# A change to a kernel

A Trainium2 kernel in raw Bass. Each change is traced through the code before it is run; then its result is given, and at the end why.

## The inputs

From the reference program:

~~~python
D_MODEL = 1024
BATCH = 1
SEQ = 128
DEPTH = 2
DEC_BATCH = 1
DEC_SEQ = 256
PAST_LEN = 128
GRID_W = 64
N_MIX = (DEPTH + 1) // 2
N_CONV = DEPTH // 2
MLA_HEADS = 8
MLA_NOPE = 64
MLA_ROPE = 32
MLA_V = 64
Q_LORA = 384
KV_LORA = 256
ROPE_BASE = 10000.0
Q_BLOCK = 128
RET_HEADS = 8
RET_DK = 64
RET_DV = 64
RET_CHUNK = 128
EVEN_SPLITS = (Q_LORA, KV_LORA, MLA_ROPE, RET_HEADS * RET_DK, RET_HEADS * RET_DK,
               RET_HEADS * RET_DV, RET_HEADS * RET_DV)
IN_EVEN = sum(EVEN_SPLITS)
MIX_WIDTH = MLA_HEADS * MLA_V + RET_HEADS * RET_DV
CONV_W = 3
D_FF = 2816
N_EXPERTS = 8
TOP_K = 2
D_FF_EXPERT = 2816
ALPHA = (2.0 * DEPTH) ** 0.25
BETA = (8.0 * DEPTH) ** -0.25
kernel_name = 'hybrid_mla_retention_shortconv_diffusion_step'
~~~

The reference program's inputs, by name, type and shape:

~~~text
x_prompt: float32 [1, 128, 1024]
x_sample: float32 [1, 256, 1024]
c: float32 [1, 1024]
cache_ckv: float32 [1, 1, 128, 256]
cache_kpe: float32 [1, 1, 128, 32]
state_ret_fwd: float32 [1, 1, 8, 64, 64]
state_ret_bwd: float32 [1, 1, 8, 64, 64]
c_ctx: float32 [1024]
w_mod: float32 [2, 1024, 6144]
b_mod: float32 [2, 6144]
ln_g: float32 [2, 2, 1024]
ln_b: float32 [2, 2, 1024]
w_in_mix: float32 [1, 1024, 2720]
q_a_gain: float32 [1, 384]
kv_a_gain: float32 [1, 256]
w_q_b: float32 [1, 384, 768]
w_kv_b: float32 [1, 256, 1024]
ret_decay_fwd: float32 [1, 8]
ret_decay_bwd: float32 [1, 8]
w_out_mix: float32 [1, 1024, 1024]
w_in_conv: float32 [1, 1024, 3072]
conv_w: float32 [1, 3, 1024]
w_out_conv: float32 [1, 1024, 1024]
ffn_gate: float32 [1, 1024, 2816]
ffn_up: float32 [1, 1024, 2816]
ffn_down: float32 [1, 2816, 1024]
router_w: float32 [1, 1024, 8]
router_b: float32 [1, 8]
exp_gate: float32 [1, 8, 1024, 2816]
exp_up: float32 [1, 8, 1024, 2816]
exp_down: float32 [1, 8, 2816, 1024]
~~~

## The kernel

This version passes the check below. Parts that the changes do not touch are left out, as marked.

~~~python
from contextlib import ExitStack
import numpy as np
import concourse.bass as bass
from concourse import mybir
from concourse.bass import ds
F32 = mybir.dt.float32
F32R = mybir.dt.float32r
I32 = mybir.dt.int32
ALU = mybir.AluOpType
ACT = mybir.ActivationFunctionType
AX = mybir.AxisListType.X
P = 128
D = 1024
KD = D // P
TILES = 3
T_ALL = TILES * P
PAST = 128
Q_LORA, KV_LORA, ROPE, NOPE, HEADS, DV = 384, 256, 32, 64, 8, 64
HD = HEADS * DV
KQ, KKV = Q_LORA // P, KV_LORA // P
IN_EVEN = Q_LORA + KV_LORA + ROPE + 4 * HD
FF = 2816
N_EXP = 8
GRID_W = 64
ALPHA = (2.0 * 2) ** 0.25
# ... lines 26 to 28 left out
C_Q, C_KV, C_PE = 0, Q_LORA, Q_LORA + KV_LORA
C_RQ = C_PE + ROPE
C_RK, C_RV, C_RG = C_RQ + HD, C_RQ + 2 * HD, C_RQ + 3 * HD
PROJ_CHUNKS = [(0, 512), (512, C_RQ - 512), (C_RQ, 512), (C_RK, 512), (C_RV, 512), (C_RG, 512)]
UNIT = 2048
RAW = 3
SPLIT = 3
AHEAD = 2
PAIR = 256
PAIRS = FF // PAIR
PHASE_PAIRS = [range(0, 6), range(6, PAIRS)]
PHASE_DOWN = [[2] * len(p) for p in PHASE_PAIRS]
FFN_UNITS = 3 * PAIRS
GATHER_AT = FFN_UNITS - 5
MOD_CHUNKS = [(layer, v, h) for layer in (0, 1) for v in range(6) for h in (0, 1)]
MOD_FIRST = [0, 1, 2, 3]
MOD_AFTER_PROJ = [[4, 5], [6], [7, 8], [9, 12], [13, 14], [15]]
MOD_IN_FFN = [10, 11]
MOD_AFTER_CONV = [[16, 17], [18, 19], [20], [21]]
MOD_LAST = [22, 23]
MOD_ORDER = (MOD_FIRST + sum(MOD_AFTER_PROJ, []) + MOD_IN_FFN + sum(MOD_AFTER_CONV, []) + MOD_LAST)
MOD_POSTS = [sum(2 if MOD_CHUNKS[g][1] % 3 == 2 else 1 for g in MOD_ORDER[:i]) for i in range(len(MOD_ORDER) + 1)]
GATE_PLACE = [MOD_ORDER.index(g) for g in (4, 10, 16, 22)]
FFN_PHASE0 = 2 * len(PHASE_PAIRS[0]) + len(PHASE_DOWN[0])
def _stream():
    out, at = [], {}
    def add(name, n, key=None):
        at[name if key is None else (name, key)] = len(out)
        out.extend((name, key, i) for i in range(n))
# ... lines 58 to 61 left out
    for c, (_, width) in enumerate(PROJ_CHUNKS):
# ... lines 63 to 74 left out
STREAM, AT = _stream()
U_MOE = len(STREAM)
U_KV, U_QA, U_QB, U_OUT0, U_OUT1 = (AT[x] for x in ("kv", "qa", "qb", "out0", "out1"))
assert FFN_UNITS % RAW == 0 and FFN_UNITS % SPLIT == 0
def dense_unit(u):
# ... lines 80 to 86 stand in the diff
    row, col = i[:, None], i[None, :]
    parts = {}
# ... lines 89 to 116 left out
    at, cols = 0, {}
    for k, v in parts.items():
        cols[k] = (at, at + v.shape[1])
# ... lines 120 to 124 left out
def weight_unit(w, n, expert=None):
# ... lines 126 to 150 stand in the diff
    name, key, i = STREAM[n]
    if name == "mod":
        layer, v, half = MOD_CHUNKS[key]
        return chunk(w["w_mod"][layer], (2 * v + half) * 512, 512, 4 * i, 4)
    if name == "proj":
# ... lines 156 to 162 stand in the diff
        return chunk(w["w_q_b"][0], HD, HEADS * ROPE, 0, KQ)
    if name == "ffn":
# ... lines 165 to 186 stand in the diff
        sems = {}
        def sem(name):
            if name not in sems:
                sems[name] = ctx.enter_context(nc.semaphore(name))
            return sems[name]
        KB = 1024
# ... lines 193 to 202 left out
        def place(name, shape, dtype, where, offset=0):
# ... lines 204 to 207 left out
        raw = own("raw", [P, RAW, UNIT])
        w_hi = own("w_hi", [P, SPLIT, UNIT], F32R)
        w_lo = own("w_lo", [P, SPLIT, UNIT], F32R)
        X = own("X", [P, TILES, D])
        R_H, R_G, R_P, R_Y = region(24 * KB), region(24 * KB), region(36 * KB), region(12 * KB)
        R_S = region(9 * KB)
        const = own("const", [P, CONST.shape[1]])
        gate_bc = own("gate_bc", [P, 2, D])
# ... lines 216 to 230 left out
        hT = [place(f"hT_{x}", [P, KD, T_ALL], F32R, R_H, o * KB) for x, o in (("hi", 0), ("lo", 12))]
# ... lines 232 to 241 left out
        H_tok = [place(f"H_{x}", [P, TILES, D], F32R, R_H, o * KB) for x, o in (("hi", 0), ("lo", 12))]
# ... lines 243 to 271 left out
        rt = place("rt", [P, 12, TILES, N_EXP], F32, R_P, 24 * KB)
        mix = [place(f"mix_{x}", [P, TILES, HD], F32, R_Y, o * KB) for x, o in (("att", 0), ("ret", 6))]
        Y = place("Y", [P, TILES, D], F32, R_Y)
# ... lines 275 to 277 left out
        y_last = [gT[0][:, 4 * x:4 * x + 4, P:T_ALL] for x in (0, 1)]
# ... lines 279 to 288 left out
        selT = place("selT", [P, 3, T_ALL], F32R, R_S, 4608)
        rank_tab = place("rank_tab", [P, 2, P], F32, R_P, 28 * KB)
# ... lines 291 to 300 left out
        ps = ctx.enter_context(nc.psum_tensor("ps", [P, 8, 512], F32))
        block = ctx.enter_context(nc.Block())
        def val(k, per, e):
# ... lines 304 to 318 stand in the diff
                while done[0] < min(n + AHEAD + 1, U_MOE + AHEAD + 1):
# ... lines 320 to 322 left out
        def split_in_loop(eng, one, u, e):
# ... lines 324 to 326 left out
            else:
                with eng.If(e < N_EXP - 1):
                    one(eng, U_MOE + u + AHEAD, e)
# ... lines 330 to 336 stand in the diff
        def product3(out, a, b, start, stop, lanes=1):
            nc.tensor.matmul(out, a[0], b[0], start=start, stop=False)
            nc.tensor.matmul(out, a[0], b[1], start=False, stop=False)
            return nc.tensor.matmul(out, a[1], b[0], start=False, stop=stop)
        def mod_sums(g):
            return m4_last[:, MOD_LAST.index(g), :] if g in MOD_LAST else m4[:, :]
        ckv_dst, kpe_dst = outs[2], outs[3]
# ... lines 344 to 359 stand in the diff
            rows(8, 8, 0, t["c"].rearrange("b (r n) -> (b r) n", n=P))
            rows(R_QG, 3, 0, t["q_a_gain"].rearrange("b (r n) -> (b r) n", n=P))
# ... lines 362 to 373 left out
            for i in range(TILES):
                sp.wait_ge(sem(f"y_ready{i}"), 1)
                dst = outs[0][0] if i == 0 else outs[1][0, (i - 1) * P:i * P, :]
# ... lines 377 to 384 left out
        def _(pool):
            step = [0]
            def chain(ins):
                step[0] += 1
                ins.then_inc(sem("pool_step"), 1)
                pool.wait_ge(sem("pool_step"), step[0])
            def get(dst, src, name):
                pool.dma_start(dst, src).then_inc(sem(name), 16)
# ... lines 393 to 434 left out
            for k in range(4):
                layer, sub = k // 2, k % 2
                if k == 0:
                    pool.wait_ge(sem("mix_ready"), TILES)
# ... lines 439 to 444 stand in the diff
                for j, name in enumerate(("ln_g", "ln_b")):
                    get((last_rows if k == 3 else ln_rows)[:, j, :], t[name][layer, sub].unsqueeze(0).broadcast_to([P, D]), "ln_rows_in")
                if k < 3:
                    nl, nv = ((0, 5), (1, 2), (1, 5))[k]
                    pool.wait_ge(sem("post_done"), MOD_POSTS[GATE_PLACE[k] + 2])
                    get(gate_bias[:, :], t["b_mod"][nl][nv * D:(nv + 1) * D].unsqueeze(0).broadcast_to([P, D]), "gbias_in")
                for i in range(TILES):
                    if k == 3 and i == 2:
# ... lines 453 to 455 left out
                        pool.tensor_tensor(X[:, 0, :], X[:, 0, :], last_rows[:, 1, :], ALU.add).then_inc(sem("y_ready0"), 1)
                    pool.wait_ge(sem("ln_var"), TILES * k + i + 1)
                    pool.tensor_tensor(mv[:, i, 3:4], mv[:, i, 2:3], cst("mhalf")[:, 0:1], ALU.pow).then_inc(sem("ln_pow"), 1)
                if k < 3:
                    pool.wait_ge(sem("xT_ready"), 2 * TILES * (k + 2))
                    pool.wait_ge(sem("ln_rows_in"), 32 * (k + 1))
# ... lines 462 to 473 stand in the diff
            mm = nc.tensor.matmul
            pending = []
            def mod_products(g):
# ... lines 477 to 479 left out
                for half in (0, 1):
                    w = Weights(pe, AT["mod", g] + half)
                    for k in range(4):
                        kc, cols = 4 * half + k, slice(k * 512, (k + 1) * 512)
# ... lines 484 to 497 stand in the diff
                           start=True, stop=True).then_inc(sem("post_ready"), 1)
                else:
                    for k in range(4):
                        last = mm(ps[:, 7, 2 * k:2 * k + 2], m4[:, k * P:(k + 1) * P], cst("selcol"),
                                  start=True, stop=True)
                    last.then_inc(sem("post_ready"), 1)
            def modulations(chunks, flush=False):
                for g in chunks:
                    if pending:
                        mod_post(pending.pop())
                    mod_products(g)
# ... lines 509 to 516 stand in the diff
                        for j in range(4):
                            kc = 4 * half + j
                            last = nc.tensor.transpose(ps[:, 2 * i + half, j * P:(j + 1) * P],
                                                       X[:, i, kc * P:(kc + 1) * P], ident)
                        last.then_inc(sem("xT_ready"), 1)
            def input_ready(k, i, half):
                pe.wait_ge(sem("hT_ready"), 2 * TILES * k + 2 * i + half + 1)
# ... lines 524 to 559 left out
            pe.wait_ge(sem("post_done"), MOD_POSTS[MOD_ORDER.index(10)])
# ... lines 561 to 748 left out
            def down(src, widths, unit, acc, tiles, first, last_phase, ready, e=None, by_tile=False):
                k = 0
                for u, nk in enumerate(widths):
# ... lines 752 to 756 left out
                    for i, kk in sorted(order) if tiled else order:
                        for half in (0, 1):
                            cols = slice(kk * D + half * 512, kk * D + half * 512 + 512)
# ... lines 760 to 769 left out
            def ready_mix(k):
# ... lines 771 to 775 left out
                elif k == 0:
# ... lines 777 to 784 stand in the diff
                acc = (lambda i, half: 2 + half) if single else all_banks
                def turn_prod(c):
                    pe.wait_ge(sem("prod_ready"), val(pairs0 + c + 1, per, e))
                    prev = c - 1 if tiles == 3 else c - 2
                    if pairs0 + prev >= 0 and prev >= 0:
                        pe.wait_ge(sem("pT_lo"), val(pairs0 + prev + 1, per, e))
# ... lines 791 to 797 left out
                for phase in (0, 1):
                    pairs = PHASE_PAIRS[phase]
                    waiting = None
                    for c in pairs:
# ... lines 802 to 815 stand in the diff
                            after_unit(u)
                            u += 1
                        waiting = c
                    if not single:
                        pe.wait_ge(sem("prod_ready"), val(pairs0 + waiting + 1, per, e))
# ... lines 821 to 831 left out
            def dense_phase(phase):
                if phase == 0:
# ... lines 834 to 840 stand in the diff
            for f in range(4):
                for third in range(3):
                    w = Weights(pe, AT["conv", f] + third)
                    for j in (0, 1):
                        if f:
                            pe.wait_ge(sem(("conv_c_in", "z_ready", "by_ready")[third]), 2 * (f - 1) + j + 1)
                        for k in range(KD):
                            cols = slice(k * 256 + j * P, k * 256 + (j + 1) * P)
# ... lines 849 to 856 left out
            def ready_conv(k):
                if k == 0:
                    pe.wait_ge(sem("by_lo"), KD)
            for g in MOD_LAST:
# ... lines 861 to 891 stand in the diff
            def gather(g, bank):
                pe.wait_ge(sem("sel_ready"), g + 1)
                for half in (0, 1):
                    cols = slice(half * 512, half * 512 + 512)
# ... lines 896 to 914 left out
                    pe.wait_ge(sem("yst_lo"), q + 1)
# ... lines 916 to 987 left out
        def _(act):
            split = splitter(lambda n: act_split(act, n))
            step = [0]
            def chain(ins):
                step[0] += 1
                ins.then_inc(sem("act_step"), 1)
                act.wait_ge(sem("act_step"), step[0])
# ... lines 995 to 1029 left out
            act.wait_ge(sem("post_done"), MOD_POSTS[len(MOD_FIRST)])
# ... lines 1031 to 1143 left out
            def ffn(unit, tiles, e, splits, after_phase):
                pairs0 = 0 if e is None else PAIRS
                per = None if e is None else PAIRS
                def hidden_hi(c):
                    act.wait_ge(sem("pT_turned"), val(pairs0 + c + 1, per, e))
                    k = 2 * (c - PHASE_PAIRS[0 if c < 6 else 1][0])
                    for i in range(tiles):
                        b = (7 if i == 2 else 6) if tiles == 3 else 6 + c % 2
                        o = (i % 2) * PAIR
                        last = nc.scalar.copy(prodT[0][:, k:k + 2, i * P:(i + 1) * P],
                                              ps[:, b, o:o + PAIR].rearrange("p (j n) -> p j n", j=2))
                    last.then_inc(sem("pT_hi"), 1)
                u = 0
                for phase in (0, 1):
                    waiting = None
                    for c in PHASE_PAIRS[phase]:
                        for half in (0, 1):
                            splits(u)
                            u += 1
                            if half == 0 and waiting is not None:
                                hidden_hi(waiting)
                        waiting = c
                        act.wait_ge(sem("w_used"), val(unit(u - 1) + 1, FFN_UNITS, e))
                        for i in range(tiles):
                            b = (c + phase) % 2 * tiles + i
                            last = nc.scalar.activation(prod[:, i, :], ps[:, b, 0:PAIR], ACT.Silu)
                        last.then_inc(sem("sg_ready"), 1)
                    for d_ in range(len(PHASE_DOWN[phase])):
                        splits(u)
                        u += 1
                        if d_ == 0:
                            hidden_hi(waiting)
                    after_phase(phase, u)
# ... lines 1177 to 1180 left out
            for f in range(4):
                for third in range(3):
                    unit = AT["conv", f] + third
                    split(unit)
                    for j in (0, 1):
# ... lines 1186 to 1194 left out
                        if third == 2:
                            act.wait_ge(sem("by_ready"), 2 * f + j + 1)
                            nc.scalar.copy(byT[0][:, 2 * f + j, :], conv_y[:, j, :]).then_inc(sem("by_hi"), 1)
# ... lines 1198 to 1203 left out
            modulate(3, 6, 7, dst=hfT)
# ... lines 1205 to 1211 stand in the diff
            def rows_in(g, bank, rows):
# ... lines 1213 to 1271 left out
        def _(dve):
# ... lines 1273 to 1275 left out
            stt = nc.vector.scalar_tensor_tensor
            def chain(ins):
# ... lines 1278 to 1290 stand in the diff
                else:
                    dve.wait_ge(sem("post_ready"), posts + 1)
                    bcol = (cols0[:, R_BMOD:R_BMOD + 48] if layer == 0 else cols1[:, 0:48])
                    b = bcol[:, v * KD + 4 * half:v * KD + 4 * half + 4].unsqueeze(2).broadcast_to([P, 4, 2])
                    src = ps[:, 7, 0:8].rearrange("p (k c) -> p k c", c=2)
                    slot = 4 * layer + 2 * (v // 3) + v % 3
                    stt(mod_col[:, slot, 4 * half:4 * half + 4, :], src, float(v % 3), b, ALU.add, ALU.add).then_inc(sem("post_done"), 1)
# ... lines 1298 to 1310 left out
                dve.wait_ge(sem("post_done"), posts)
# ... lines 1312 to 1315 left out
            def input_lo(norm, i):
                for half in (0, 1):
                    n = 2 * i + half
                    part = (slice(None), slice(4 * half, 4 * half + 4), slice(i * P, (i + 1) * P))
                    dve.wait_ge(sem("hT_hi"), 2 * TILES * norm + n + 1)
                    tt(hT[1][part], hf[:, n % 2, :, :], hT[0][part].bitcast(F32), ALU.subtract).then_inc(sem("hT_ready"), 1)
            def layer_norm(k, summed, ready):
                halves = lambda ap: ap.rearrange("p (a n) -> p a n", a=2)
                def weigh(i):
                    ready(i)
                    s, y, g = summed(i), halves(Y[:, i, :]), halves(gate_bc[:, min(i, 1), :])
                    chain(tt(y, s, g, ALU.mult))
# ... lines 1328 to 1334 stand in the diff
                    ts(mv[:, i, 2:3], mv[:, i, 1:2], LN_EPS, None, ALU.add).then_inc(sem("ln_var"), 1)
                def normalise(i):
                    dve.wait_ge(sem("ln_pow"), TILES * k + i + 1)
                    ts(X[:, i, :], X[:, i, :], mv[:, i, 0:1], mv[:, i, 3:4], ALU.subtract, ALU.mult).then_inc(sem("x_ready"), 1)
                def follow(i):
                    if k < 2:
                        input_lo(k + 1, i)
                    elif k == 3 and i:
                        dve.wait_ge(sem("x_ready"), TILES * k + i + 1)
                        dve.wait_ge(sem("ln_rows_in"), 32 * (k + 1))
                        chain(tt(X[:, i, :], X[:, i, :], last_rows[:, 0, :], ALU.mult))
                        tt(X[:, i, :], X[:, i, :], last_rows[:, 1, :], ALU.add).then_inc(sem(f"y_ready{i}"), 1)
                weigh(0), moments(0)
                weigh(1), normalise(0), moments(1), follow(0)
                weigh(2), normalise(1), moments(2), follow(1)
                normalise(2), follow(2)
            def sums_ready(k, last_unit):
                def wait(i):
                    if i < TILES - 1:
                        dve.wait_ge(sem("acc_out"), (TILES - 1) * k + i + 1)
                    else:
                        dve.wait_ge(sem("w_used"), last_unit + 1)
                return wait
# ... lines 1358 to 1552 left out
            def dense_phase(phase, u):
                if phase == 0:
                    dve.wait_ge(sem("w_used"), dense_unit(u - 1) + 1)
                    for i in range(TILES):
                        last = nc.vector.tensor_copy(Y[:, i, :].rearrange("p (a n) -> p a n", a=2), acc(i))
# ... lines 1558 to 1569 stand in the diff
                last = nc.vector.memset(zz[:, :, a:a + 1], 0.0)
                chain(last)
            cw = lambda tap, k: cols0[:, R_CONVW + tap * KD + k:R_CONVW + tap * KD + k + 1]
            for f in range(4):
                for third in range(3):
                    unit = AT["conv", f] + third
                    split(unit)
                    for j in (0, 1):
# ... lines 1578 to 1596 left out
                        elif third == 2:
# ... lines 1598 to 1603 left out
                            tt(byT[1][:, k, :], conv_y[:, j, :], byT[0][:, k, :].bitcast(F32), ALU.subtract).then_inc(sem("by_lo"), 1)
# ... lines 1605 to 1607 left out
            for g in MOD_LAST:
                split(AT["mod", g])
                split(AT["mod", g] + 1)
            for u in range(4):
# ... lines 1612 to 1619 stand in the diff
            R = lambda j: rt[:, j, :, :]
            per_tile = lambda ap: ap.unsqueeze(2).broadcast_to([P, TILES, N_EXP])
# ... lines 1622 to 1634 left out
            tt(R(0), R(3), R(5), ALU.add).then_inc(sem("chosen"), 1)
            dve.wait_ge(sem("chosen"), 1)
            tt(small[:, 0:TILES], m2, m1, ALU.subtract).then_inc(sem("chosen_max"), 1)
# ... lines 1638 to 1644 stand in the diff
            chain(ts(w1, ex, 1.0, None, ALU.add))
            chain(nc.vector.reciprocal(w1, w1))
            chain(tt(ex, ex, w1, ALU.mult))
            chain(tt(R(3), R(3), per_tile(w1), ALU.mult))
            chain(tt(R(5), R(5), per_tile(ex), ALU.mult))
# ... lines 1650 to 1664 stand in the diff
            ones = sums[0][:, :, N_EXP + 1:2 * N_EXP + 1]
# ... lines 1666 to 1668 left out
            for j, shift in enumerate((1, 2, 4, 8)):
                a, b = sums[j % 2], sums[1 - j % 2]
# ... lines 1671 to 1678 stand in the diff
                last.then_inc(sem("sel_ready"), 1)
            def gathered_lo(g, bank, s):
                for half in (0, 1):
                    cols = slice(s * P, (s + 1) * P)
                    dve.wait_ge(sem("g_hi"), g * 2 + (half + 1))
                    tt(gT[1][:, 4 * half:4 * half + 4, cols], ps[:, bank + half, :].rearrange("p (k n) -> p k n", k=4),
                       gT[0][:, 4 * half:4 * half + 4, cols].bitcast(F32), ALU.subtract).then_inc(sem("g_lo"), 1)
# ... lines 1686 to 1726 left out
                               y[0][:, :, :].bitcast(F32), ALU.subtract).then_inc(sem("yst_lo"), 1)
# ... lines 1728 to 1747 left out
def kernel(**inputs):
# ... lines 1749 to 1761 left out
    outs = [nc.dram_tensor(f"out_{i}", s, mybir.dt.from_np(np.dtype(d)), kind="ExternalOutput").ap()
# ... lines 1763 to 1766 left out
~~~

## The check

Each version is built for the chip and then run in the instruction-level simulator with its race detector on. The run must end, and the outputs must be finite and agree with the reference within bounds. A version can fail by a data race, a semaphore race, a deadlock, NaN or inf, wrong values, a read of memory that it has not written, or a refusal by the build. The simulator fills memory that was never written with NaN and refuses most reads of bytes that still belong to an earlier tile.

## Change 1, to the kernel above

~~~diff
--- before.py
+++ after.py
@@ -80,7 +80,6 @@
     return AT["ffn", 0] + u if u < FFN_PHASE0 else AT["ffn", 1] + u - FFN_PHASE0
 def expert_unit(u):
     return U_MOE + u
-TOKEN_BANKS = (0, 1, 2, 4, 5, 7)
 R_COND, R_QG, R_CONVW, R_BMOD = 0, 16, 19, 43
 def _constants():
     i = np.arange(P, dtype=np.float32)
@@ -126,25 +125,19 @@
     def chunk(mat, c0, width, k0, nk):
         half = (nk + 1) // 2
         src = mat.rearrange("(k p) n -> p k n", p=P)
-        return nk * width, [((a * width, b * width), b - a, src[:, k0 + a:k0 + b, c0:c0 + width])
-                            for a, b in ((0, half), (half, nk))]
-    def rows(mat, k0, nk):
+        return [(b - a, src[:, k0 + a:k0 + b, c0:c0 + width]) for a, b in ((0, half), (half, nk))]
+    def rows(mat, k0):
         src = mat.rearrange("(k p) n -> p k n", p=P)
-        if nk == 2:
-            return 2 * D, [((a * D, (a + 1) * D), 1, src[:, k0 + a:k0 + a + 1, :]) for a in (0, 1)]
-        return D, [((a * 512, (a + 1) * 512), 1, src[:, k0:k0 + 1, a * 512:(a + 1) * 512]) for a in (0, 1)]
-    def mod(layer, i):
-        return chunk(w["w_mod"][layer], (i // 2) * 512, 512, 4 * (i % 2), 4)
+        return [(1, src[:, k0 + a:k0 + a + 1, :]) for a in (0, 1)]
     def ffn(gate, up, down, i):
         for phase in (0, 1):
             pairs, downs = PHASE_PAIRS[phase], PHASE_DOWN[phase]
             if i < 2 * len(pairs):
                 c, k0 = pairs[i // 2] * PAIR, 4 * (i % 2)
-                return UNIT, [(s, None, m.rearrange("(k p) n -> p k n", p=P)[:, k0:k0 + 4, c:c + PAIR])
-                              for s, m in enumerate((gate, up))]
+                return [(4, m.rearrange("(k p) n -> p k n", p=P)[:, k0:k0 + 4, c:c + PAIR]) for m in (gate, up)]
             i -= 2 * len(pairs)
             if i < len(downs):
-                return rows(down, 2 * pairs[0] + sum(downs[:i]), downs[i])
+                return rows(down, 2 * pairs[0] + 2 * i)
             i -= len(downs)
     if n >= U_MOE:
         return ffn(w["exp_gate"][0][expert], w["exp_up"][0][expert], w["exp_down"][0][expert], n - U_MOE)
@@ -156,7 +149,7 @@
         c0, width = PROJ_CHUNKS[key]
         return chunk(w["w_in_mix"][0], c0, width, 4 * i, 4 if width == 512 else KD)
     if name == "kv":
-        return rows(w["w_kv_b"][0], 0, 2)
+        return rows(w["w_kv_b"][0], 0)
     if name == "qa":
         return chunk(w["w_q_b"][0], 0, HD, 0, KQ)
     if name == "qb":
@@ -165,22 +158,13 @@
         return ffn(w["ffn_gate"][0], w["ffn_up"][0], w["ffn_down"][0], i + FFN_PHASE0 * key)
     if name == "conv":
         return chunk(w["w_in_conv"][0], (1, 2, 0)[i] * D + key * 256, 256, 0, KD)
-    return rows(w["w_out_mix" if name == "out0" else "w_out_conv"][0], 2 * i, 2)
-def unit_words(n):
-    name, key, i = STREAM[n] if n < U_MOE else ("moe", None, n - U_MOE)
-    if name in ("ffn", "moe"):
-        i += FFN_PHASE0 if key == 1 else 0
-        for phase in (0, 1):
-            if i < 2 * len(PHASE_PAIRS[phase]):
-                return UNIT
-            i -= 2 * len(PHASE_PAIRS[phase])
-            if i < len(PHASE_DOWN[phase]):
-                return PHASE_DOWN[phase][i] * D
-            i -= len(PHASE_DOWN[phase])
-        return UNIT
+    return rows(w["w_out_mix" if name == "out0" else "w_out_conv"][0], 2 * i)
+def unit_parts(n):
+    name, key, _ = STREAM[n] if n < U_MOE else ("moe", None, 0)
+    first, words = {"qa": (2 * HD, KQ * HD), "qb": (2 * HEADS * ROPE, KQ * HEADS * ROPE)}.get(name, (UNIT // 2, UNIT))
     if name == "proj" and PROJ_CHUNKS[key][1] < 512:
-        return KD * PROJ_CHUNKS[key][1]
-    return {"qa": KQ * HD, "qb": KQ * HEADS * ROPE}.get(name, UNIT)
+        first, words = (c * PROJ_CHUNKS[key][1] for c in (KD // 2, KD))
+    return slice(0, first), slice(first, words)
 def build(nc, t, outs):
     ctx = ExitStack()
     with ctx:
@@ -304,15 +288,17 @@
             return k if e is None else e * per + k
         def act_split(act, n, e=None):
             s = n % SPLIT
-            act.wait_ge(sem(f"raw_landed{n % RAW}"), val(32 * (n // RAW + 1), 32 * FFN_UNITS // RAW, e))
             if n >= SPLIT:
                 act.wait_ge(sem("w_used"), val(n - SPLIT + 1, FFN_UNITS, e))
-            nc.scalar.copy(w_hi[:, s, 0:unit_words(n)], raw[:, n % RAW, 0:unit_words(n)]).then_inc(sem("w_hi_ready"), 1)
+            for part, cols in enumerate(unit_parts(n)):
+                act.wait_ge(sem(f"raw_landed{n % RAW}_{part}"), val(16 * (n // RAW + 1), 16 * FFN_UNITS // RAW, e))
+                nc.scalar.copy(w_hi[:, s, cols], raw[:, n % RAW, cols]).then_inc(sem("w_hi_ready"), 1)
         def dve_split(dve, n, e=None):
-            s, m = n % SPLIT, unit_words(n)
-            dve.wait_ge(sem("w_hi_ready"), val(n + 1, FFN_UNITS, e))
-            nc.vector.tensor_tensor(w_lo[:, s, 0:m], raw[:, n % RAW, 0:m], w_hi[:, s, 0:m].bitcast(F32),
-                                    ALU.subtract).then_inc(sem("w_ready"), 1)
+            s = n % SPLIT
+            for part, cols in enumerate(unit_parts(n)):
+                dve.wait_ge(sem("w_hi_ready"), val(2 * n + part + 1, 2 * FFN_UNITS, e))
+                nc.vector.tensor_tensor(w_lo[:, s, cols], raw[:, n % RAW, cols], w_hi[:, s, cols].bitcast(F32),
+                                        ALU.subtract).then_inc(sem("w_ready"), 1)
         def splitter(one):
             done = [0]
             def upto(n):
@@ -330,7 +316,7 @@
                 eng.nop()
         class Weights:
             def __init__(self, pe, n, e=None):
-                pe.wait_ge(sem("w_ready"), val(n + 1, FFN_UNITS, e))
+                pe.wait_ge(sem("w_ready"), val(2 * n + 2, 2 * FFN_UNITS, e))
                 self.hi, self.lo = w_hi[:, n % SPLIT, :], w_lo[:, n % SPLIT, :]
             def used(self, ins):
                 ins.then_inc(sem("w_used"), 1)
@@ -344,16 +330,12 @@
         @block.sync
         def _(sp):
             def load(n, e=None):
-                if n >= RAW:
-                    sp.wait_ge(sem("w_ready"), val(n - RAW + 1, FFN_UNITS, e))
-                _, parts = weight_unit(t, n, e)
-                slot = raw[:, n % RAW, :]
-                for where, nk, src in parts:
-                    if nk is None:
-                        dst = slot.rearrange("p (k s n) -> p k s n", k=4, s=2)[:, :, where, :]
-                    else:
-                        dst = slot[:, where[0]:where[1]].rearrange("p (k n) -> p k n", k=nk)
-                    sp.dma_start(dst, src).then_inc(sem(f"raw_landed{n % RAW}"), 16)
+                for (nk, src), (part, cols) in zip(weight_unit(t, n, e), enumerate(unit_parts(n))):
+                    if n >= RAW:
+                        parts = part + 1 if cols.stop <= unit_parts(n - RAW)[part].stop else 2
+                        sp.wait_ge(sem("w_ready"), val(2 * (n - RAW) + parts, 2 * FFN_UNITS, e))
+                    dst = raw[:, n % RAW, cols].rearrange("p (k n) -> p k n", k=nk)
+                    sp.dma_start(dst, src).then_inc(sem(f"raw_landed{n % RAW}_{part}"), 16)
             def rows(at, n, part, src):
                 sp.dma_start(vec_rows[at:at + n, part, :], src).then_inc(sem("rows_in"), 16)
             rows(0, 8, 0, t["c_ctx"].rearrange("(r n) -> r n", n=P))
@@ -439,6 +421,10 @@
                 elif k == 3:
                     pool.wait_ge(sem("x_full"), 3 * TILES)
                     get(rank_tab[:, :, :], t["ranks"].rearrange("p (a n) -> p a n", a=2), "ranks_in")
+                    chain(pool.memset(selT[:, 0, :].bitcast(F32), 0.0))
+                    pool.wait_ge(sem("post_done"), MOD_POSTS[-1])
+                    chain(pool.memset(y_last[0].bitcast(F32), 0.0))
+                    pool.memset(y_last[1].bitcast(F32), 0.0).then_inc(sem("yst_lo"), 1)
                     pool.wait_ge(sem("gathers_done"), 1)
                 else:
                     pool.wait_ge(sem("x_full"), TILES * k)
@@ -462,12 +448,6 @@
                     for i in range(TILES):
                         chain(pool.tensor_tensor(X[:, i, :], X[:, i, :], ln_rows[:, 0, :], ALU.mult))
                         pool.tensor_tensor(X[:, i, :], X[:, i, :], ln_rows[:, 1, :], ALU.add).then_inc(sem("x_full"), 1)
-                if k == 2:
-                    pool.wait_ge(sem("x_full"), 3 * TILES)
-                    pool.wait_ge(sem("post_done"), MOD_POSTS[-1])
-                    chain(pool.memset(selT[:, 0, :].bitcast(F32), 0.0))
-                    chain(pool.memset(y_last[0].bitcast(F32), 0.0))
-                    pool.memset(y_last[1].bitcast(F32), 0.0).then_inc(sem("yst_lo"), 1)
             pool.wait_ge(sem("small_out"), 16 * 6)
         @block.tensor
         def _(pe):
@@ -484,14 +464,14 @@
                         mm(ps[:, 6, :], st_cond[:, kc, :], w.hi[:, cols], start=kc == 0, stop=False)
                         last = mm(ps[:, 6, :], st_cond[:, kc, :], w.lo[:, cols], start=False, stop=kc == KD - 1)
                     w.used(last)
-            def mod_post(g):
+            def mod_post(g, conds=(0, 1)):
                 place_ = MOD_ORDER.index(g)
                 pe.wait_ge(sem("m4_ready"), place_ + 1)
                 posts = MOD_POSTS[place_]
                 if posts >= 1:
                     pe.wait_ge(sem("post_done"), posts)
                 if MOD_CHUNKS[g][1] % 3 == 2:
-                    for cond in (0, 1):
+                    for cond in conds:
                         if cond:
                             pe.wait_ge(sem("post_done"), posts + 1)
                         mm(ps[:, 7, :], cst("selrow")[:, cond * P:(cond + 1) * P], mod_sums(g),
@@ -509,8 +489,8 @@
                     pending.append(g)
                 if flush and pending:
                     mod_post(pending.pop())
-            def turn_x(k):
-                for i in range(TILES):
+            def turn_x(k, tiles=range(TILES)):
+                for i in tiles:
                     if k:
                         pe.wait_ge(sem("x_ready"), TILES * (k - 1) + i + 1)
                     for half in (0, 1):
@@ -777,8 +757,8 @@
                     pe.wait_ge(sem("mixT_ready"), 4)
             for _ in down(mixT, [2] * 4, U_OUT0, all_banks, TILES, True, True, ready_mix, by_tile=True):
                 pass
-            turn_x(1)
-            def ffn(src, unit, tiles, e, after_unit=lambda u: None, after_phase=lambda phase: None):
+            def ffn(src, unit, tiles, e, before_tile=lambda u, i: None, after_unit=lambda u: None,
+                    after_phase=lambda phase: None):
                 pairs0 = 0 if e is None else PAIRS
                 per = None if e is None else PAIRS
                 single = tiles == 1
@@ -802,14 +782,13 @@
                         for half in (0, 1):
                             w = Weights(pe, unit(u), e)
                             for i in range(tiles):
-                                if e is None and u < 2:
-                                    input_ready(1, i, u)
+                                before_tile(u, i)
                                 b = (c + phase) % 2 * tiles + i
                                 for k in range(4):
-                                    cols = slice(k * 512, (k + 1) * 512)
-                                    last = product3(ps[:, b, :], [x[:, 4 * half + k, i * P:(i + 1) * P] for x in src],
-                                                    (w.hi[:, cols], w.lo[:, cols]), half == 0 and k == 0,
-                                                    half == 1 and k == 3)
+                                    last = product3(ps[:, b, :].rearrange("p (s n) -> p s n", s=2),
+                                                    [x[:, 4 * half + k, i * P:(i + 1) * P] for x in src],
+                                                    [x.rearrange("p (s k n) -> p k s n", s=2, k=4)[:, k] for x in (w.hi, w.lo)],
+                                                    half == 0 and k == 0, half == 1 and k == 3)
                             w.used(last)
                             if half == 0 and waiting is not None:
                                 turn_prod(waiting)
@@ -834,7 +813,12 @@
                     modulations(MOD_IN_FFN, flush=True)
                     pe.wait_ge(sem("post_done"), MOD_POSTS[MOD_ORDER.index(16)])
                     pe.wait_ge(sem("dense_in"), 1)
-            ffn(hT, dense_unit, TILES, None, after_phase=dense_phase)
+            def dense_input(u, i):
+                if u == 0 and i < 2:
+                    turn_x(1, (0, 1) if i == 0 else (2,))
+                if u < 2:
+                    input_ready(1, i, u)
+            ffn(hT, dense_unit, TILES, None, before_tile=dense_input, after_phase=dense_phase)
             turn_x(2)
             input_ready(2, TILES - 1, 1)
             m = 0
@@ -861,31 +845,33 @@
                 mod_products(g)
             for _ in down(byT, [2] * 4, U_OUT1, all_banks, TILES, True, True, ready_conv, by_tile=True):
                 pass
-            turn_x(3)
-            for g in MOD_LAST:
-                mod_post(g)
+            mod_post(MOD_LAST[0], (0,))
             pe.wait_ge(sem("rtr_in"), 32)
+            turn_x(3, (0, 1))
             for i in range(TILES):
                 pe.wait_ge(sem("hf_ready"), 3 * 2 * TILES + 2 * i + 2)
+                if i == 1:
+                    turn_x(3, (2,))
                 for k in range(KD):
                     last = mm(ps[:, 6, i * N_EXP:(i + 1) * N_EXP], hfT[:, k, i * P:(i + 1) * P], rtr_w[:, k, :],
                               start=k == 0, stop=k == KD - 1)
             last.then_inc(sem("logits_out"), 1)
-            pe.wait_ge(sem("post_done"), MOD_POSTS[-1])
             for n in range(2 * TILES):
                 i, q = n // 2, n % 2
                 for k in range(4):
-                    last = nc.tensor.transpose(ps[:, TOKEN_BANKS[n], k * P:(k + 1) * P],
+                    last = nc.tensor.transpose(ps[:, n, k * P:(k + 1) * P],
                                                hfT[:, 4 * q + k, i * P:(i + 1) * P], ident)
                 last.then_inc(sem("Ht_turned"), 1)
             pe.wait_ge(sem("chosen"), 1)
             pe.wait_ge(sem("ranks_in"), 16)
             for lag in range(TILES):
-                mm(ps[:, 3, lag * N_EXP:TILES * N_EXP], rank_tab[:, 1 if lag else 0, :],
+                mm(ps[:, 6, lag * N_EXP:TILES * N_EXP], rank_tab[:, 1 if lag else 0, :],
                    rt[:, 0, 0:TILES - lag, :], start=lag == 0, stop=lag == TILES - 1)
             for j in range(TILES):
-                last = mm(ps[:, 3, 3 * N_EXP:4 * N_EXP], rank_tab[:, 1, :], rt[:, 0, j, :], start=j == 0, stop=j == TILES - 1)
+                last = mm(ps[:, 6, 3 * N_EXP:4 * N_EXP], rank_tab[:, 1, :], rt[:, 0, j, :], start=j == 0, stop=j == TILES - 1)
             last.then_inc(sem("ranks_out"), 1)
+            mod_post(MOD_LAST[0], (1,))
+            mod_post(MOD_LAST[1])
             pe.wait_ge(sem("counts_ready"), 1)
             pe.wait_ge(sem("Ht_hi"), 2 * TILES)
             pe.wait_ge(sem("Ht_lo"), 2 * TILES)
@@ -1205,7 +1191,7 @@
             for n in range(2 * TILES):
                 i, q = n // 2, n % 2
                 act.wait_ge(sem("Ht_turned"), n + 1)
-                nc.scalar.copy(H_tok[0][:, i, q * 512:(q + 1) * 512], ps[:, TOKEN_BANKS[n], :]).then_inc(sem("Ht_hi"), 1)
+                nc.scalar.copy(H_tok[0][:, i, q * 512:(q + 1) * 512], ps[:, n, :]).then_inc(sem("Ht_hi"), 1)
             act.wait_ge(sem("chosen_max"), 1)
             nc.scalar.activation(small[:, 8:8 + TILES], small[:, 0:TILES], ACT.Exp).then_inc(sem("gate_exp"), 1)
             act.wait_ge(sem("counts_ready"), 1)
@@ -1278,13 +1264,13 @@
                 step[0] += 1
                 ins.then_inc(sem("dve_step"), 1)
                 dve.wait_ge(sem("dve_step"), step[0])
-            def mod_out(g):
+            def mod_out(g, conds=(0, 1)):
                 layer, v, half = MOD_CHUNKS[g]
                 posts = MOD_POSTS[MOD_ORDER.index(g)]
                 if v % 3 == 2:
                     if half == 0:
                         dve.wait_ge(sem("gbias_in"), 16 * (2 * layer + v // 3 + 1))
-                    for cond in (0, 1):
+                    for cond in conds:
                         dve.wait_ge(sem("post_ready"), posts + cond + 1)
                         cols = slice(half * 512, half * 512 + 512)
                         tt(gate_bc[:, cond, cols], ps[:, 7, :], gate_bias[:, cols], ALU.add).then_inc(sem("post_done"), 1)
@@ -1328,7 +1314,8 @@
                 def moments(i):
                     if k:
                         dve.wait_ge(sem("x_full"), TILES * (k - 1) + i + 1)
-                    chain(stt(X[:, i, :], X[:, i, :], ALPHA, Y[:, i, :], ALU.mult, ALU.add))
+                    alpha = 1.0 if k == 1 else ALPHA
+                    chain(stt(X[:, i, :], X[:, i, :], alpha, Y[:, i, :], ALU.mult, ALU.add))
                     for a in (0, 1):
                         chain(nc.vector.bn_stats(stats[:, i, a, :], X[:, i, a * 512:(a + 1) * 512]))
                     chain(nc.vector.bn_aggr(mv[:, i, 0:2], stats[:, i, :, :].rearrange("p a n -> p (a n)")))
@@ -1558,12 +1545,13 @@
                     last.then_inc(sem("dense_in"), 1)
                     dve.wait_ge(sem("dense_in"), 1)
                     modulations(MOD_IN_FFN, flush=True)
-            def both_phases(i):
-                y = Y[:, i, :].rearrange("p (a n) -> p a n", a=2)
-                chain(tt(y, acc(i), y, ALU.add))
-                return y
+                    dve.wait_ge(sem("post_done"), MOD_POSTS[MOD_ORDER.index(MOD_IN_FFN[-1]) + 1])
+                    dve.wait_ge(sem("x_full"), TILES)
+                    for i in range(TILES):
+                        chain(tt(Y[:, i, :], Y[:, i, :], gate_bc[:, min(i, 1), :], ALU.mult))
+                        chain(stt(X[:, i, :], X[:, i, :], ALPHA, Y[:, i, :], ALU.mult, ALU.add))
             ffn(dense_unit, TILES, None, lambda u: split(dense_unit(u)), dense_phase)
-            layer_norm(1, both_phases, sums_ready(1, dense_unit(FFN_UNITS - 1)))
+            layer_norm(1, acc, sums_ready(1, dense_unit(FFN_UNITS - 1)))
             spans = ((0, 0, P), (P + 2, P, 2 * P))
             zz = zpad[:, :, :]
             for a in (0, P + 1, P + 2, T_ALL + 3):
@@ -1612,8 +1600,7 @@
                 split(U_OUT1 + u)
             layer_norm(2, acc, sums_ready(2, U_OUT1 + 3))
             split(U_MOE)
-            for g in MOD_LAST:
-                mod_out(g)
+            mod_out(MOD_LAST[0], (0,))
             for m in range(6):
                 nc.vector.memset(Y[:, m // 2, (m % 2) * 512:(m % 2) * 512 + 512], 0.0).then_inc(sem("y_added"), 1)
             dve.wait_ge(sem("logits_out"), 1)
@@ -1638,7 +1625,7 @@
             for n in range(2 * TILES):
                 i, q = n // 2, n % 2
                 dve.wait_ge(sem("Ht_hi"), n + 1)
-                tt(H_tok[1][:, i, q * 512:(q + 1) * 512], ps[:, TOKEN_BANKS[n], :],
+                tt(H_tok[1][:, i, q * 512:(q + 1) * 512], ps[:, n, :],
                    H_tok[0][:, i, q * 512:(q + 1) * 512].bitcast(F32), ALU.subtract).then_inc(sem("Ht_lo"), 1)
             dve.wait_ge(sem("gate_exp"), 1)
             ex, w1 = small[:, 8:11], small[:, 16:19]
@@ -1650,15 +1637,16 @@
             chain(nc.vector.memset(comb[:, :, 0:1], 0.0))
             chain(tt(comb[:, :, 1:N_EXP + 1], R(3), R(5), ALU.add))
             dve.wait_ge(sem("ranks_out"), 1)
+            mod_out(MOD_LAST[0], (1,))
             chain(nc.vector.memset(posm[:, :, N_EXP:], -1.0))
             pm = posm[:, :, 0:N_EXP]
-            chain(stt(pm, ps[:, 3, 0:24].rearrange("p (i n) -> p i n", i=TILES), 1.0, R(0), ALU.add, ALU.mult))
+            chain(stt(pm, ps[:, 6, 0:24].rearrange("p (i n) -> p i n", i=TILES), 1.0, R(0), ALU.add, ALU.mult))
             chain(ts(pm, pm, -1.0, None, ALU.add))
-            cnt, big, huge = (rt[:, 6 + j, 0, :] for j in range(3))
+            cnt, big, huge = (R(j)[:, 0, :] for j in (1, 2, 4))
             sums = [rt[:, 8 + 2 * j:10 + 2 * j, :, :].rearrange("p r i n -> p r (i n)") for j in (0, 1)]
             for a in sums:
                 chain(nc.vector.memset(a[:, :, 0:N_EXP + 1], 0.0))
-            chain(nc.vector.tensor_copy(cnt, ps[:, 3, 24:32]))
+            chain(nc.vector.tensor_copy(cnt, ps[:, 6, 24:32]))
             chain(ts(big, cnt, float(P), None, ALU.is_gt))
             chain(ts(huge, cnt, float(2 * P), None, ALU.is_gt))
             chain(nc.vector.tensor_copy(counts[:, 0, 0:N_EXP], cnt))
@@ -1671,8 +1659,8 @@
                 chain(tt(b[:, :, N_EXP:2 * N_EXP + 1], a[:, :, N_EXP:2 * N_EXP + 1],
                          a[:, :, N_EXP - shift:2 * N_EXP + 1 - shift], ALU.add))
             nc.vector.tensor_copy(counts[:, 1:3, :], sums[0][:, :, N_EXP:2 * N_EXP + 1]).then_inc(sem("counts_ready"), 1)
+            mod_out(MOD_LAST[1])
             dve.wait_ge(sem("counts_ready"), 1)
-            dve.wait_ge(sem("yst_lo"), 1)
             def select(g, s, column):
                 for i in range(TILES):
                     last = ts(sel[:, i, :], cst("iota"), float(s * P), posm[:, i, column], ALU.add, ALU.is_equal)
~~~

### Trace

1. The diff, in order.
- `TOKEN_BANKS` goes; token transposes use PSUM banks `n` = 0..5.
- `chunk`, `rows`, `ffn` in `weight_unit` return exactly two `(nk, src)` parts; gate and up lie one after the other in the slot.
- `unit_words` becomes `unit_parts`, two slices.
- `act_split`, `dve_split`, `Weights`, `load`: two increments per unit on `w_hi_ready` and `w_ready`; `raw_landed{r}_{part}`.
- Pool: memsets of `selT` slot 0 and `y_last` move from the end of k=2 into k=3; the selT one precedes the `post_done` wait.
- `mod_post`/`mod_out` take `conds`; `turn_x` takes `tiles`.
- `turn_x(1)` moves inside the dense `ffn` through `before_tile`; the rhs becomes a strided view.
- PE tail: g=22 cond 0, `rtr_in`, turn of tiles 0,1, logits with tile 2's turn between; rank sums to bank 6; the rest of the modulation posts after them.
- DVE: phase-0 dense sums are folded into X; alpha 1.0 for k=1; mod_out split up; `cnt, big, huge` in R(1), R(2), R(4); the `yst_lo` wait goes.

2. Do the two parts fit every unit? mod, proj 512: nk=4, half 2, 2·512=1024, slices 0:1024 and 1024:2048. Narrow proj: C_RQ−512=160, nk=8, 4·160=640 and 1280. qa: nk=3, half 2, 1024 then 1536. qb: width 256, 512 then 768. conv: 4·256=1024. rows: D each. ffn gate and up: 4·256=1024 each. Every `rearrange("p (k n)...", k=nk)` divides. All `PHASE_DOWN` entries are 2, so `2 * pairs[0] + 2 * i` equals the old sum. The removed `mod` had no printed caller, since the `"mod"` branch calls `chunk`.

3. Does PE read the new layout? `rearrange("p (s k n) -> p k s n", s=2, k=4)[:, k]` gives [P,2,256] with step 1024 between gate and up. The output is [P,2,256] of one bank: gate in 0:256, up in 256:512. Silu reads `ps[:, b, 0:PAIR]`, still gate. 512 columns stay within one bank.

4. Semaphore counts for weights. Unit 0: ACT waits `raw_landed0_0` ≥16, copies, w_hi_ready 1; part 1 gives 2. DVE waits 1, then 2; PE waits w_ready 2. Unit 3: RAW slot 0, raw_landed 32; w_used ≥1. In expert e, 2·33 per expert, and 16·33/3=176 landings per slot part: one DMA per part, 11 units per slot. Agrees.
Reload: part 0 of n waits `2(n-3)+1` when its stop is inside the old part 0, otherwise +2; part 1 always waits +2. Narrow proj before a full unit: 1024 > 640, so +2. At the expert wrap n−RAW names units of 1024/1024, like the expert's. The w_ready increment follows ACT's copy and DVE's read of that part. One DMA per semaphore is in flight.

5. Can the moved `turn_x(1)` deadlock? PE now first waits w_ready of dense unit 0. DVE's `layer_norm(0)` stops in follow(0) for hT_hi, which needs the transposes. So the split of dense unit 0 must precede the norm. The splitter runs to n+AHEAD+1, so a split of U_OUT0+3 also does U_OUT0+4 and +5, needing w_used only through unit U_OUT0+2. DVE's out0 lines are left out; the printed out1 pattern is `split(U_OUT1 + u)` before `layer_norm`. No cycle is seen.

6. Order within it: tiles 0 and 1 turn into banks 0..3, `input_ready(1,0,0)` waits 7, tile 0 writes bank 0, whose transpose ACT has read. Then tile 2 turns into banks 4,5 after x_ready 3, which follows DVE's read of tile 2's sums there. Tile 1 writes bank 1 after hT_ready 9 (bank 1 read at 8); tile 2 writes bank 2 after 11. Must modulate wait for all tiles? follow(0) waits for tile 0's hT_hi before normalise(1) issues, so modulation had to go by tile already. The same closes the interleaving of turn_x(3): hf_ready 20, then 22, tile 2's turn, then 24.

7. Dense sums. After `dense_in`, modulations 10 and 11 (layer 0, v=5) are flushed, DVE waits their posts and `x_full` ≥3. Pool's x_full needs xT_ready 12, given in unit 0. X becomes ALPHA·X + g·y0; then layer_norm(1) overwrites Y with acc·g and adds with alpha 1.0. The same sum. The turn has already read X, and Pool has written its last for k=0.

8. Tail posts. g=22: PE cond 0 gives post_ready posts+1; DVE consumes it after layer_norm(2). gbias_in 64 comes from Pool k=2. Logits overwrite bank 6: is g=23's product already copied, now that m4_ready 24 is not awaited there? DVE's printed MOD_LAST code only splits and reads bank 7, and Pool cannot read PSUM, so ACT copies; Ht copies came after mod_post in the old order, so that copy stands before or within modulate(3), and if it stands before, hf_ready 20 follows it on ACT's FIFO.
Ranks go to bank 6 after `chosen`, after logits are read. After ranks_out PE posts cond 1; DVE reads bank 7. Then g=23: cond 0, and PE waits post_done for cond 1 while DVE finishes counts without PE. Both proceed.
Could a gather hit bank 6 or 7 while DVE still reads? gather waits `sel_ready`, which DVE raises after `mod_out(MOD_LAST[1])` and after reading cnt. Ordered.

9. Token banks 0..5: all modulate reads are done by hf_ready 24, so the transposes are free, and the old post_done wait was needed only where bank 7 was used, as far as printed lines show. The homes of m4_last and gate_bias are left out, so their reads moving later cannot be checked.

10. `cnt, big, huge` in slots 1, 2, 4: the later printed uses are R(0), R(3), R(5). Old `huge` in slot 8 lay on sums[0]'s zero pad; the new slots leave it. Lines 1622–1634 are left out, but cnt is written after their results are consumed on the same engine.

11. Pool in k=3: ranks DMA is issued before the post_done wait, so ranks cannot block on it. post_done's last value needs ranks, not Pool's memset. No cycle. `selT` slot 0 is cleared without post_done; it needs whatever lay at R_S 4608 to be dead, which is not printed.

12. The removed DVE wait on `yst_lo`. What orders y_last's memset before later writers of gT columns P:384? The first gather (s=0) writes columns 0:P, disjoint. PE still has `pe.wait_ge(sem("yst_lo"), q + 1)`, value 1 at q=0. DVE's own yst_lo increments belong to an expert's output; if q=0 precedes that on PE, the wait is met by Pool alone. The order around it is left out; nothing printed contradicts it.

13. `rtr_in` now comes before turn_x(3). Its loader is left out; no printed line ties it to the turn.

14. Weighing: counts, layouts, banks and the split posts close. The riskiest new access is the y_last and selT clearing without DVE's wait, closed by PE's `yst_lo` wait; second are reads of m4_last moved past other writes, with placement unseen. A failure would most likely be a data race there. The forecast is a pass.

Verdict before the run: it passes the check (chance of passing: 73 in 100).

### Result

The version passed the check.

## Why change 1 passed

A near version failed with a data race:

~~~text
RaceCondition: Single-core race (core 0)
WRITE(raw_49) without proper synchronization with prior op READ(raw_49) which is DVE instruction #48, but this WRITE is only synchronized with DVE instructions through #47. The current op is SDMA packets on HWDGE queue of SP (qSPDynamicHW) engines 0,1,2,3,4,5,6,7,8,9,10,11,12,13,14,15 (#47 on engine 0).
Prior Instruction I-11706 : DVE TensorTensor wait:S[w_hi_ready]>=30 out=[dt.float32r@w_lo_51_set+4736:[[6144, 128], [1, 640]]] in=[dt.float32@raw_49_set+4736:[[6144, 128], [1, 640]], dt.float32@w_hi_50_set+4736:[[6144, 128], [1, 640]]] op=AluOpType.subtract  update:S[w_ready]++1
[cut]
~~~

From that version to this one (the hunks that bear on the fault; 20 others are left out):

~~~diff
--- before.py
+++ after.py
@@ -334,5 +333,6 @@
                 for (nk, src), (part, cols) in zip(weight_unit(t, n, e), enumerate(unit_parts(n))):
                     if n >= RAW:
-                        sp.wait_ge(sem("w_ready"), val(2 * (n - RAW) + part + 1, 2 * FFN_UNITS, e))
+                        parts = part + 1 if cols.stop <= unit_parts(n - RAW)[part].stop else 2
+                        sp.wait_ge(sem("w_ready"), val(2 * (n - RAW) + parts, 2 * FFN_UNITS, e))
                     dst = raw[:, n % RAW, cols].rearrange("p (k n) -> p k n", k=nk)
                     sp.dma_start(dst, src).then_inc(sem(f"raw_landed{n % RAW}_{part}"), 16)
~~~

The easiest place to break is reloading a `raw` slot once `w_ready` counts half units, because halves differ in length. The narrow projection has `PROJ_CHUNKS` width 160, so `unit_parts` gives 0:640 and 640:1280; most units give 0:1024 and 1024:2048.

In the near version the load waited `2 * (n - RAW) + part + 1`. Its message names a DVE read waiting `w_hi_ready` >= 30, which is 2·14+1+1: unit 14, part 1, of slot 14 % 3 = 2. The offset 4736 is 2·2048 + 640, with 640 words. Unit 17 is next in that slot. Its part 0 waited only for 29, part 0 of unit 14, so a write reaching past word 640 met part 1 still being read. That 17 runs to 1024 is likely; the message does not print the write's range.

The passing line is `parts = part + 1 if cols.stop <= unit_parts(n - RAW)[part].stop else 2`. 1024 <= 640 is false, so the wait is 30. Before change 1, one `w_ready` per unit, waited before both DMAs, covered this.

The rule comes from code and message: the reload's wait must cover the last reader of every overwritten byte. The DMA page adds that the wait sits on the issuing sequencer, before dispatch.

The trace in hindsight. Step 4 decided it: "Narrow proj before a full unit: 1024 > 640, so +2" is exactly the wait the near version lacked, and its counts (32, 176, 66 per expert) recount correctly. Step 14 ranked the `y_last` and `selT` clearing as riskiest; the near run instead broke on the reload closed in step 4.

Left-out lines carried steps 5 (the out0 splits and stream order), 6 (`modulate` going by tile), 8 (the copy of bank 6), 9 (`m4_last`, `gate_bias`), 10, 11 (`selT` neighbours), 12 and 13. The pass settles those doubts for the simulator's check, not for the chip.

To carry over. When a per-unit completion count is split into parts and the units differ in part length, compare each part's new byte range with the previous occupant's parts, and make the reload wait at least for the last part it overlaps and for the old part on the same landing semaphore.
